# A change to a kernel

A Trainium2 kernel in Tile. Each change is traced through the code before it is run; then its result is given, and at the end why.

## The inputs

From the reference program:

~~~python
D_MODEL = 1024
BATCH = 1
SEQ = 1024
DEPTH = 2
N_MIXERS = 2
EXPAND = 2
E = EXPAND * D_MODEL
A_HEADS = 4
A_DH = E // A_HEADS
A_CONV = 4
QKV_BLOCK = 4
CHUNK = 64
B_CONV = 3
PLE_DIM = 256
N_A = (DEPTH + 1) // 2
N_B = DEPTH // 2
ALPHA = (2.0 * DEPTH) ** 0.25
BETA = (8.0 * DEPTH) ** -0.25
LN_EPS = 1e-5
GN_EPS = 1e-6
kernel_name = "hybrid_mlstm_shortconv_deepnorm"
_drawn_inputs = setup_inputs
def setup_inputs(seed: int = 0) -> dict:
    key = jax.random.key(seed)
    ks = jax.random.split(key, 24)
    nrm = jax.random.normal
    f32 = jnp.float32
    return {
        "x": nrm(ks[0], (BATCH, SEQ, D_MODEL), f32),
        "p": nrm(ks[1], (DEPTH, BATCH, SEQ, PLE_DIM), f32),
        "a_w_in": nrm(ks[2], (N_A, D_MODEL, 3 * E + 2 * A_HEADS), f32) * D_MODEL ** -0.5,
        "a_conv_w": nrm(ks[3], (N_A, A_CONV, E), f32) * A_CONV ** -0.5,
        "a_conv_b": 0.01 * nrm(ks[4], (N_A, E), f32),
        "a_w_q": nrm(ks[5], (N_A, E // QKV_BLOCK, QKV_BLOCK, QKV_BLOCK), f32) * QKV_BLOCK ** -0.5,
        "a_w_k": nrm(ks[6], (N_A, E // QKV_BLOCK, QKV_BLOCK, QKV_BLOCK), f32) * QKV_BLOCK ** -0.5,
        "a_w_v": nrm(ks[7], (N_A, E // QKV_BLOCK, QKV_BLOCK, QKV_BLOCK), f32) * QKV_BLOCK ** -0.5,
        "a_b_i": 0.1 * nrm(ks[8], (N_A, A_HEADS), f32),
        "a_b_f": jnp.linspace(3.0, 6.0, A_HEADS, dtype=f32)[None, :] + 0.1 * nrm(ks[9], (N_A, A_HEADS), f32),
        "a_gn_w": 1.0 + 0.02 * nrm(ks[10], (N_A, E), f32),
        "a_skip": 1.0 + 0.02 * nrm(ks[11], (N_A, E), f32),
        "a_w_out": nrm(ks[12], (N_A, E, D_MODEL), f32) * (E ** -0.5) * BETA,
        "b_w_in": nrm(ks[13], (N_B, D_MODEL, 4 * E), f32) * D_MODEL ** -0.5,
        "b_conv_w": nrm(ks[14], (N_B, B_CONV, E), f32) * B_CONV ** -0.5,
        "b_w_out": nrm(ks[15], (N_B, E, D_MODEL), f32) * (E ** -0.5) * BETA,
        "ln_g": 1.0 + 0.02 * nrm(ks[16], (DEPTH, D_MODEL), f32),
        "ln_b": 0.02 * nrm(ks[17], (DEPTH, D_MODEL), f32),
        "ple_w": nrm(ks[18], (DEPTH, PLE_DIM, D_MODEL), f32) * PLE_DIM ** -0.5,
        "ple_gate_w": nrm(ks[19], (DEPTH, D_MODEL, D_MODEL), f32) * D_MODEL ** -0.5,
    }
def setup_inputs(seed=0):
    import zlib
    import numpy as np
    out = dict(_drawn_inputs(seed))
    spreads = {}
    factors = {'a_conv_b': 8.0, 'a_b_i': 64.0, 'a_gn_w': 47.093, 'a_skip': 43.168}
    for name, (base, spread) in spreads.items():
        noise = np.random.default_rng([zlib.crc32(name.encode()), seed]).standard_normal(out[name].shape)
        drawn = base * np.exp(spread * noise) if base else spread * noise
        out[name] = __import__('jax').numpy.asarray(drawn.astype(out[name].dtype))
    for name, factor in factors.items():
        out[name] = (out[name] * factor).astype(out[name].dtype)
    return out
~~~

## The kernel

This version passes the check below.

~~~python
import math
from contextlib import ExitStack
import concourse.bass as bass
import concourse.tile as tile
from concourse import mybir
from concourse._compat import with_exitstack
F32 = mybir.dt.float32
F32R = mybir.dt.float32r
AF = mybir.ActivationFunctionType
ALU = mybir.AluOpType
P = 128
HALF = 512
SEQ = 1024
DM = 1024
E = 2048
HEADS = 4
CTH = 4
ALPHA = 4.0 ** 0.25
LN_EPS = 1e-5
GN_EPS = 1e-6
FAR = 1.0e30
SLOTS = 98
WARM = 10
GATE_WAITS = (1, 2, 3)
EARLY = "XXOXXO"
PACE = 2.2
AHEAD = {"load": 6, "split": 4}
ATTN = {"load": 4, "split": 2}
@with_exitstack
def trunk(ctx: ExitStack, tc: tile.TileContext, I, out: bass.AP):
    nc = tc.nc
    cp = ctx.enter_context(tc.tile_pool(name="const", bufs=1))
    sl = ctx.enter_context(tc.tile_pool(name="slots", bufs=SLOTS))
    sm = ctx.enter_context(tc.tile_pool(name="small", bufs=4))
    ps = ctx.enter_context(tc.tile_pool(name="psum", bufs=8, space=bass.MemoryType.PSUM))
    dr = ctx.enter_context(tc.tile_pool(name="scratch", bufs=1, space=bass.MemoryType.DRAM))
    count = [0]
    part = ["a"]
    def slot(dt=F32):
        count[0] += 1
        return sl.tile([P, HALF], dt, tag="s", name=f"{part[0]}_{count[0]}")
    def bank(dt=F32):
        count[0] += 1
        return ps.tile([P, HALF], dt, tag="p", name=f"P{part[0]}_{count[0]}")
    def small(shape, tag):
        count[0] += 1
        return sm.tile(shape, F32, tag=tag, name=f"{tag}{count[0]}")
    def const(shape, name):
        return cp.tile(shape, F32, name=name)
    mm = nc.tensor.matmul
    def split(src, hi_on, lo_on):
        hi, lo = slot(F32R), slot(F32R)
        if hi_on == "act":
            nc.scalar.copy(hi, src)
        else:
            nc.vector.tensor_copy(hi, src)
        (nc.vector if lo_on == "dve" else nc.gpsimd).tensor_tensor(
            out=lo, in0=src, in1=hi.bitcast(F32), op=ALU.subtract)
        return hi, lo
    def cols(j, n=P):
        return slice(j * n, (j + 1) * n)
    def three(acc, lhs, rhs, first, last):
        (lh, ll), (rh, rl) = lhs, rhs
        mm(acc, lh, rh, start=first, stop=False)
        mm(acc, lh, rl, start=False, stop=False)
        mm(acc, ll, rh, start=False, stop=last)
    xcdram = dr.tile([16, 2, P, HALF], F32, name="xcdram")
    ydram = dr.tile([16, 2, P, HALF], F32, name="ydram")
    mdram = dr.tile([32, P], F32, name="mdram")
    x2dram = dr.tile([8, 2, P, HALF], F32, name="x2dram")
    stream = []
    WA, WB = I["wa"], I["wb"]
    for h in range(HEADS):
        nx, no = 0, 0
        for what in EARLY + "O" * (CTH - EARLY.count("O")):
            if what == "X":
                stream += [("wx", WA[CTH * h + nx, j]) for j in range(2)]
                nx += 1
            else:
                for n in (1, 2):
                    stream += [("wa", WA[16 * n + CTH * h + no, j]) for j in range(2)]
                no += 1
    for h in range(2):
        for c in range(2):
            for k in range(16):
                if c == 0:
                    stream.append(("ya", ydram[k, h]))
                stream.append(("woa", I["woa"][cols(k), cols(c, HALF)]))
    for h in range(2):
        for c in range(8):
            stream += [("wga", I["wga"][c, j]) for j in range(2)]
    for c in range(16):
        for n in (1, 2, 3, 0):
            stream += [("wb", WB[16 * n + c, j]) for j in range(2)]
    for h in range(2):
        for c in range(2):
            for k in range(16):
                stream.append(("wob", I["wob"][cols(k), cols(c, HALF)]))
    for h in range(2):
        for c in range(8):
            stream += [("wgb", I["wgb"][c, j]) for j in range(2)]
    raws, splits = {}, {}
    pos = {"raw": 0, "split": 0, "take": 0}
    ahead = {"load": 4, "split": 2}
    def fetch_one(i):
        if i not in raws:
            raws[i] = slot()
            nc.sync.dma_start(raws[i], stream[i][1])
    def split_one(i):
        fetch_one(i)
        if i not in splits:
            splits[i] = split(raws[i], "act", "dve")
            raws[i] = None
    def prepare(n):
        while pos["split"] < min(pos["take"] + n, len(stream)):
            split_one(pos["split"])
            pos["split"] += 1
    def take(kind):
        i = pos["take"]
        assert stream[i][0] == kind, (stream[i][0], kind)
        prepare(1 + ahead["split"])
        pos["take"] += 1
        while pos["raw"] < min(i + 1 + ahead["load"], len(stream)):
            fetch_one(pos["raw"])
            pos["raw"] += 1
        got = splits[i]
        splits[i] = None
        return got
    def take2(kind):
        return [take(kind), take(kind)]
    def step(gen, n=1):
        return all([next(gen, "end") != "end" for _ in range(n)])
    def drain(gen):
        for _ in gen:
            pass
    xsplit = [[None] * 2 for _ in range(8)]
    def load_x(k, h):
        raw = slot()
        nc.sync.dma_start(raw, I["xt"][cols(k), cols(h, HALF)])
        xsplit[k][h] = split(raw, "act", "dve")
    part[0] = "start"
    warm = cp.tile([P, HALF], mybir.dt.bfloat16, name="warm")
    nc.vector.memset(warm, 0.0)
    acc = bank()
    for n in range(WARM):
        mm(acc, warm[:, :P], warm, start=(n == 0), stop=(n == WARM - 1))
    split_one(0)
    load_x(0, 0)
    split_one(2)
    for k in (1, 2, 3):
        load_x(k, 0)
    split_one(1)
    load_x(4, 0)
    split_one(3)
    for k in (5, 6, 7):
        load_x(k, 0)
    pos["split"] = 4
    cpack = const([P, sum(n for _, n in PACK)], "cpack")
    gpack = slot()[:, :320]
    where = {}
    for key, n in PACK:
        o = sum(m for _, m in PACK[:len(where)])
        where[key] = cpack[:, o:o + n]
    ident, mask = where["ident"], where["mask"]
    convw = where["convw"].rearrange("p (a b) -> p a b", b=4)
    wv = where["wv"].rearrange("p (a b c) -> p a b c", b=4, c=4)
    bconvw = where["bconvw"].rearrange("p (a b) -> p a b", b=3)
    convb, gnw, skip = (where[k] for k in ("convb", "gnw", "skip"))
    lng, lnb = (where[k].rearrange("p (a b) -> p a b", b=8) for k in ("lng", "lnb"))
    triu = gpack[:, 0:128]
    wk, wq = (gpack[:, 128 + 64 * n:192 + 64 * n].rearrange("p (a b c) -> p a b c", b=4, c=4) for n in range(2))
    wgt = gpack[:, 256:320].rearrange("p (k g) -> p k g", g=8)
    for k in range(8):
        load_x(k, 1)
        if k == 3:
            nc.sync.dma_start(cpack, I["cpack"])
            nc.sync.dma_start(gpack, I["gpack"])
    ones = const([P, P], "ones")
    nc.gpsimd.memset(ones, 1.0)
    mhalf = const([P, 4], "mhalf")
    nc.gpsimd.memset(mhalf, -0.5)
    identr = cp.tile([P, P], F32R, name="identr")
    mean = cp.tile([P, P], F32R, name="mean")
    onesr = cp.tile([P, P], F32R, name="onesr")
    qk = const([P, 4, 4, 4], "qk")
    wghl = cp.tile([P, 8, 16], F32R, name="wghl")
    def prepare_constants():
        nc.vector.tensor_copy(identr, ident)
        nc.vector.tensor_copy(onesr, ones)
        nc.vector.tensor_scalar(out=mean, in0=ones, scalar1=1.0 / DM, scalar2=None, op0=ALU.mult)
        prod = slot()[:, :256].rearrange("p (h a b c) -> p h a b c", h=4, b=4, c=4)
        for hd in range(HEADS):
            nc.vector.tensor_tensor(out=prod[:, hd], in0=wq[:, hd].unsqueeze(2).to_broadcast([P, 4, 4, 4]),
                                    in1=wk[:, hd].unsqueeze(1).to_broadcast([P, 4, 4, 4]), op=ALU.mult)
            nc.vector.tensor_reduce(out=qk[:, hd], in_=prod[:, hd], axis=mybir.AxisListType.X, op=ALU.add)
        nc.vector.tensor_scalar(out=qk, in0=qk, scalar1=512.0 ** -0.5, scalar2=None, op0=ALU.mult)
        nc.vector.tensor_copy(wghl[:, :, 0:8], wgt)
        nc.vector.tensor_tensor(out=wghl[:, :, 8:16], in0=wgt, in1=wghl[:, :, 0:8].bitcast(F32), op=ALU.subtract)
    def in_groups(ws, rhs, h, mid=None):
        accs = [bank() for _ in ws]
        for k in range(8):
            if k == 4 and mid is not None:
                mid()
            for acc, w in zip(accs, ws):
                hi, lo = w[k // 4]
                three(acc, (hi[:, cols(k % 4)], lo[:, cols(k % 4)]), rhs[k][h], k == 0, k == 7)
        return accs
    def in_group(w, rhs, h, mid=None):
        return in_groups([w], rhs, h, mid)[0]
    def transposed(parts):
        got = []
        for n in range(2):
            tp = bank(F32R)
            for j in range(4):
                nc.tensor.transpose(tp[:, cols(j)], parts[j][n], identr)
            got.append(tp.bitcast(F32))
        return got
    G = {}
    def gates():
        grow = [slot()[:16, :], slot()[:16, :]]
        for h in range(2):
            acc = bank()[:16, :]
            for k in range(8):
                for n in range(2):
                    mm(acc, wghl[:, k, :], xsplit[k][h][n], start=(k == 0 and n == 0), stop=(k == 7 and n == 1))
            nc.scalar.activation(grow[h], acc, AF.Identity, bias=where["bif"][:16, 0:1])
        yield
        gp = bank()
        for t in range(8):
            nc.tensor.transpose(gp[:, t * 16:(t + 1) * 16], grow[t // 4][:, cols(t % 4)], ident[:16, :16])
        gpv = gp[:, :128].rearrange("p (t g) -> p t g", g=16)
        gt = const([P, 8, 8], "gt")
        nc.vector.tensor_copy(gt, gpv[:, :, 0:8])
        nc.vector.tensor_tensor(out=gt, in0=gt, in1=gpv[:, :, 8:16], op=ALU.add)
        gi, gf = gt[:, :, 0:4], gt[:, :, 4:8]
        shp = [P, 8, 4]
        nabs, e1, u, lf = (const(shp, n) for n in ("nabs", "e1", "u1", "lf"))
        nc.vector.scalar_tensor_tensor(out=nabs, in0=gf, scalar=-1.0, in1=gf, op0=ALU.mult, op1=ALU.min)
        nc.scalar.activation(e1, nabs, AF.Exp)
        nc.vector.tensor_scalar(out=u, in0=e1, scalar1=1.0, scalar2=None, op0=ALU.add)
        ln = const(shp, "ln")
        nc.scalar.activation(ln, u, AF.Ln)
        du = const(shp, "du")
        nc.vector.scalar_tensor_tensor(out=du, in0=u, scalar=-1.0, in1=e1, op0=ALU.add, op1=ALU.subtract)
        nc.vector.reciprocal(u, u)
        nc.vector.tensor_tensor(out=du, in0=du, in1=u, op=ALU.mult)
        nc.vector.tensor_tensor(out=ln, in0=ln, in1=du, op=ALU.subtract)
        nc.vector.scalar_tensor_tensor(out=lf, in0=gf, scalar=0.0, in1=ln, op0=ALU.min, op1=ALU.subtract)
        yield
        ap_ = bank()
        lf2 = lf.rearrange("p t h -> p (t h)")
        mm(ap_[:, 0:32], triu, lf2, start=True, stop=True)
        mm(ap_[:, 32:64], ones, lf2, start=True, stop=True)
        at = const([P, 2, 8, 4], "at")
        nc.vector.tensor_copy(at.rearrange("p a t h -> p (a t h)"), ap_[:, :64])
        aloc, tot = at[:, 0], at[:, 1]
        b = const(shp, "bs")
        nc.vector.tensor_tensor(out=b, in0=gi, in1=aloc, op=ALU.subtract)
        yield
        bp = bank()
        nc.tensor.transpose(bp[:32, :P], b.rearrange("p t h -> p (t h)"), ident)
        br = slot()[:32, :P]
        nc.vector.tensor_copy(br, bp[:32, :P])
        cm = slot()[:32, :P]
        nc.vector.tensor_tensor_scan(out=cm, data0=br, data1=br, initial=-3.0e38, op0=ALU.max, op1=ALU.max)
        yield
        clp = bank()
        mm(clp[:, :32], cm[:, P - 1:P].to_broadcast([32, P]), ident[:32, :32], start=True, stop=True)
        cl = const([P, 8, 4], "cl")
        nc.vector.tensor_copy(cl.rearrange("p t h -> p (t h)"), clp[:, :32])
        mst = const([P, 8, 4], "mst")
        nc.vector.memset(mst[:, 0, :], 0.0)
        for h in range(HEADS):
            nc.vector.tensor_tensor_scan(out=mst[:, 1:8, h], data0=cl[:, 0:7, h], data1=tot[:, 0:7, h],
                                         initial=0.0, op0=ALU.max, op1=ALU.add)
        ws = const(shp, "ws")
        nc.vector.tensor_tensor(out=ws, in0=b, in1=tot, op=ALU.add)
        et = const([P, 8, 8, 4], "et")
        for j in range(1, 8):
            if j >= 2:
                nc.vector.tensor_tensor(out=et[:, j, 0:j - 1, :], in0=et[:, j - 1, 0:j - 1, :],
                                        in1=tot[:, j - 1:j, :].to_broadcast([P, j - 1, 4]), op=ALU.add)
            nc.vector.tensor_copy(et[:, j, j - 1, :], ws[:, j - 1, :])
        yield
        msp = bank()
        mm(msp[:32, :1], mst[0:1].rearrange("p t h -> p (t h)"), ones[0:1, 0:1], start=True, stop=True)
        msc = const([32, 1], "msc")
        nc.vector.tensor_copy(msc, msp[:32, :1])
        mrow = slot()[:32, :P]
        nc.vector.tensor_scalar(out=mrow, in0=cm, scalar1=msc[:, 0:1], scalar2=None, op0=ALU.max)
        nc.sync.dma_start(mdram, mrow)
        yield
        mtp = bank()
        nc.tensor.transpose(mtp[:, :32], mrow, ident[:32, :32])
        mj = const(shp, "mj")
        nc.vector.tensor_tensor(out=mj.rearrange("p t h -> p (t h)"), in0=mtp[:, :32],
                                in1=aloc.rearrange("p t h -> p (t h)"), op=ALU.add)
        expnm = const(shp, "expnm")
        nc.scalar.activation(expnm, mj, AF.Exp, scale=-1.0)
        G.update(b=b, et=et, expnm=expnm)
    def taps(dst, src, before, weights, n):
        for d in range(1, n):
            tap = weights[:, n - 1 - d:n - d]
            nc.vector.scalar_tensor_tensor(out=dst[:, d:], in0=src[:, :HALF - d], scalar=tap,
                                           in1=dst[:, d:], op0=ALU.mult, op1=ALU.add)
            if before is not None:
                nc.vector.scalar_tensor_tensor(out=dst[:, :d], in0=before[:, HALF - d:], scalar=tap,
                                               in1=dst[:, :d], op0=ALU.mult, op1=ALU.add)
    for hd in range(HEADS):
        part[0] = "xm"
        xm = [[None] * 2 for _ in range(CTH)]
        xc = [[None] * 2 for _ in range(CTH)]
        vt = [[None] * 4 for _ in range(2)]
        qt = [[None] * 4 for _ in range(2)]
        def mix(dst, c, src, w):
            for o in range(4):
                if c == 0:
                    dst[o] = slot()
                    nc.scalar.activation(dst[o], src, AF.Copy, scale=w[:, c, o:o + 1])
                else:
                    nc.vector.scalar_tensor_tensor(out=dst[o], in0=src, scalar=w[:, c, o:o + 1], in1=dst[o],
                                                   op0=ALU.mult, op1=ALU.add)
        def conv(c, h, acc):
            ct = CTH * hd + c
            m = slot()
            nc.scalar.copy(m, acc)
            xm[c][h] = m
            cv = slot()
            nc.scalar.activation(cv, acc, AF.Identity, bias=convb[:, ct:ct + 1], scale=convw[:, ct, 3:4])
            yield 0
            taps(cv, m, xm[c][0] if h else None, convw[:, ct, :], 4)
            yield 2.2
            sg = slot()
            nc.scalar.activation(sg, cv, AF.Sigmoid)
            mix(vt[h], c, m, wv[:, hd])
            if h:
                xm[c] = None
            m = None
            yield 2.65 if c else 0
            nc.vector.tensor_tensor(out=sg, in0=cv, in1=sg, op=ALU.mult)
            nc.sync.dma_start(xcdram[ct, h], sg)
            cv = None
            yield 0.6
            hi, lo = slot(F32R), slot(F32R)
            nc.scalar.copy(hi, sg)
            mix(qt[h], c, sg, qk[:, hd])
            yield 2.65 if c else 0
            nc.gpsimd.tensor_tensor(out=lo, in0=sg, in1=hi.bitcast(F32), op=ALU.subtract)
            xc[c][h] = hi, lo
        work = []
        credit = [0.0]
        def advance():
            gen = work.pop(0)
            cost = next(gen, None)
            if cost is not None:
                work.insert(min(1, len(work)), gen)
            return cost or 0.0
        def tick():
            credit[0] = min(credit[0], 0.0) + PACE
            while work and credit[0] > 0:
                credit[0] -= advance()
        def start_conv(c, h, acc):
            cv = conv(c, h, acc)
            next(cv)
            work.append(cv)
        side = gates() if hd == 0 else iter(())
        place = [0]
        def between():
            if place[0] not in GATE_WAITS:
                step(side)
            place[0] += 1
            tick()
        ahead.update(AHEAD)
        v = []
        def finish_values(h):
            parts = []
            for o in range(4):
                parts.append(split(vt[h][o], "act", "dve"))
                vt[h][o] = None
                if o % 2:
                    yield 1.2
            for j in range(4):
                th, tl = transposed([(hi[:, cols(j)], lo[:, cols(j)]) for hi, lo in parts])
                hi, lo = slot(F32R), slot(F32R)
                nc.scalar.copy(hi, th)
                nc.scalar.copy(lo, tl)
                v.append((hi, lo))
                yield 1.2
        def queries(h):
            q = []
            for o in range(4):
                q.append(split(qt[h][o], "act", "dve"))
                qt[h][o] = None
                if o % 2:
                    yield 1.2
            state[h] = q, maxima(h), slot()
        def maxima(h):
            m = slot()
            src = mdram.rearrange("(t h) p -> h t p", h=HEADS)[hd, 4 * h:4 * h + 4, :]
            nc.sync.dma_start(m.rearrange("p (t c) -> p t c", c=P), src.unsqueeze(0).to_broadcast([P, 4, P]))
            return m
        def decay(h, s, m):
            d = slot()
            for j in range(max(s - 4 * h, 0), 4):
                jb = 4 * h + j
                if jb == s:
                    nc.vector.scalar_tensor_tensor(out=d[:, cols(j)], in0=m[:, cols(j)],
                                                   scalar=G["b"][:, s, hd:hd + 1], in1=mask,
                                                   op0=ALU.subtract, op1=ALU.add)
                    nc.scalar.activation(d[:, cols(j)], d[:, cols(j)], AF.Exp, scale=-1.0)
                else:
                    nc.scalar.activation(d[:, cols(j)], m[:, cols(j)], AF.Exp, scale=-1.0,
                                         bias=G["et"][:, jb, s, hd:hd + 1])
            return d
        def scores(h, s, q):
            lo = P * max(s - 4 * h, 0)
            acc = bank()
            for c in range(CTH):
                xh, xl = xc[c][s // 4]
                three(acc[:, lo:], (xh[:, cols(s % 4)], xl[:, cols(s % 4)]),
                      (q[c][0][:, lo:], q[c][1][:, lo:]), c == 0, c == CTH - 1)
            return acc
        def weigh(h, s, sc, d, pacc):
            lo = P * max(s - 4 * h, 0)
            nc.vector.tensor_tensor(out=d[:, lo:], in0=sc[:, lo:], in1=d[:, lo:], op=ALU.mult)
            ph, pl = slot(F32R), slot(F32R)
            nc.scalar.copy(ph[:, lo:], d[:, lo:])
            nc.vector.tensor_tensor(out=pl[:, lo:], in0=d[:, lo:], in1=ph[:, lo:].bitcast(F32), op=ALU.subtract)
            if s == 0:
                nc.gpsimd.tensor_copy(pacc, d)
            else:
                nc.gpsimd.tensor_tensor(out=pacc[:, lo:], in0=pacc[:, lo:], in1=d[:, lo:], op=ALU.add)
            return ph, pl
        hnt = [[None] * 4 for _ in range(2)]
        def norm(h, num, pacc):
            dn = bank()
            for j in range(4):
                mm(dn[:, cols(j, 4)], pacc[:, cols(j)], ones[:, :4], start=True, stop=True)
            mv = small([P, 4, 2], "mv")
            for j in range(4):
                st = small([P, 6], "st")
                nc.vector.bn_stats(st, num[j])
                nc.vector.bn_aggr(mv[:, j, :], st)
            dd = small([P, 4], "dd")
            nc.vector.tensor_copy(dd, dn[:, :16].rearrange("p (j c) -> p j c", c=4)[:, :, 0])
            r = small([P, 4], "r")
            nc.vector.scalar_tensor_tensor(out=r, in0=dd, scalar=-1.0, in1=dd, op0=ALU.mult, op1=ALU.max)
            nc.vector.tensor_tensor(out=r, in0=r, in1=G["expnm"][:, 4 * h:4 * h + 4, hd], op=ALU.max)
            nc.vector.reciprocal(r, r)
            t = small([P, 4], "t")
            nc.vector.tensor_tensor(out=t, in0=r, in1=r, op=ALU.mult)
            nc.vector.tensor_tensor(out=t, in0=t, in1=mv[:, :, 1], op=ALU.mult)
            nc.vector.tensor_scalar(out=t, in0=t, scalar1=GN_EPS, scalar2=None, op0=ALU.add)
            rs = small([P, 4], "rs")
            nc.gpsimd.tensor_tensor(out=rs, in0=t, in1=mhalf, op=ALU.pow)
            nc.vector.tensor_tensor(out=rs, in0=rs, in1=r, op=ALU.mult)
            nb = small([P, 4], "nb")
            nc.vector.scalar_tensor_tensor(out=nb, in0=mv[:, :, 0], scalar=-1.0, in1=rs, op0=ALU.mult, op1=ALU.mult)
            hns = []
            for j in range(4):
                hn = slot()
                nc.scalar.activation(hn, num[j], AF.Identity, bias=nb[:, j:j + 1], scale=rs[:, j:j + 1])
                hns.append(hn)
            yield
            hls = [split(hn, "act", "dve") for hn in hns]
            yield
            hns = None
            for c in range(CTH):
                th, tl = transposed([(hi[:, cols(c)], lo[:, cols(c)]) for hi, lo in hls])
                hnt[h][c] = slot()
                nc.scalar.copy(hnt[h][c], th)
                nc.vector.tensor_tensor(out=hnt[h][c], in0=tl, in1=hnt[h][c], op=ALU.add)
                yield
        items = [(0, s) for s in range(4)] + [(1, s) for s in range(8)]
        state = {}
        pend = []
        def lead():
            h, s = items[len(pend)]
            q, m, pacc = state[h]
            d = decay(h, s, m)
            sc = scores(h, s, q)
            pend.append(weigh(h, s, sc, d, pacc))
        def project_gates(c, mid):
            wo = take2("wa")
            wz = take2("wa")
            for h in range(2):
                so, sz = slot(), slot()
                acc = in_group(wo, xsplit, h, mid)
                nc.scalar.activation(so, acc, AF.Sigmoid)
                mid()
                acc = in_group(wz, xsplit, h, mid)
                nc.scalar.activation(sz, acc, AF.Sigmoid)
                nc.vector.tensor_tensor(out=sz, in0=acc, in1=sz, op=ALU.mult)
                held.append((c, h, so, sz))
                mid()
        def apply_gates(c, h, so, sz):
            ct = CTH * hd + c
            x = slot()
            nc.sync.dma_start(x, xcdram[ct, h])
            nc.vector.scalar_tensor_tensor(out=so, in0=hnt[h][c], scalar=gnw[:, ct:ct + 1], in1=so,
                                           op0=ALU.mult, op1=ALU.mult)
            nc.vector.scalar_tensor_tensor(out=so, in0=x, scalar=skip[:, ct:ct + 1], in1=so,
                                           op0=ALU.mult, op1=ALU.add)
            nc.vector.tensor_tensor(out=sz, in0=sz, in1=so, op=ALU.mult)
            nc.sync.dma_start(ydram[ct, h], sz)
        held = []
        nx, no = 0, 0
        if hd == 0:
            ws = [take2("wx"), take2("wx")]
            accs = in_groups(ws, xsplit, 0)
            start_conv(0, 0, accs[0])
            start_conv(1, 0, accs[1])
            prepare_constants()
            tick()
            accs = in_groups(ws, xsplit, 1, tick)
            tick()
            start_conv(0, 1, accs[0])
            start_conv(1, 1, accs[1])
            tick()
            step(side)
            tick()
            nx = 2
        for what in EARLY[nx:]:
            if what == "X":
                part[0] = "xm"
                w = take2("wx")
                for h in range(2):
                    acc = in_group(w, xsplit, h, between)
                    between()
                    start_conv(nx, h, acc)
                nx += 1
                if nx == CTH:
                    work += [finish_values(0), queries(0)]
                    last = finish_values(1)
            else:
                part[0] = "oz"
                project_gates(no, between)
                no += 1
        while work:
            advance()
        drain(side)
        ahead.update(ATTN)
        part[0] = "at"
        work += [last, queries(1)]
        lead()
        lead()
        num = None
        side = iter(())
        for i, (h, s) in enumerate(items):
            tick()
            if i == 3:
                while work:
                    advance()
            if i not in (2, 3) and len(pend) < len(items):
                lead()
            if s == 0:
                num = [bank() for _ in range(4)]
            ph, pl = pend[i]
            pend[i] = None
            for j in range(max(s - 4 * h, 0), 4):
                three(num[j], (ph[:, cols(j)], pl[:, cols(j)]), v[s], s == 0, s == 4 * h + j)
            if i >= 4:
                step(side)
            if i >= 9:
                prepare(i - 6)
            if s == 4 * h + 3:
                drain(side)
                side = norm(h, num, state[h][2])
                step(side)
                if h == 0:
                    lead()
                    lead()
        part[0] = "oz"
        if hd == HEADS - 1:
            ahead.update(load=16, split=3)
        def settle():
            if not step(side) and held:
                apply_gates(*held.pop(0))
        for c in range(no, CTH):
            project_gates(c, settle)
        drain(side)
        for item in held:
            apply_gates(*item)
    def summed(total, x):
        if not total:
            total.append(x)
        elif len(total) == 1:
            total.append(slot())
            nc.gpsimd.tensor_tensor(out=total[1], in0=total[0], in1=x, op=ALU.add)
        else:
            nc.gpsimd.tensor_tensor(out=total[1], in0=total[1], in1=x, op=ALU.add)
    def project(h, ysp, wkind, residual, r, total):
        ysplit = [None] * 16
        for c in range(2):
            res = []
            acc = [bank() for _ in range(4)]
            for k in range(16):
                if c == 0:
                    ysplit[k] = ysp(k)
                wh, wl = take(wkind)
                if k == 8:
                    for t in range(4):
                        x = slot()
                        nc.sync.dma_start(x, residual(4 * c + t, h))
                        res.append(x)
                for t in range(4):
                    three(acc[t], (wh[:, cols(t)], wl[:, cols(t)]), ysplit[k], k == 0, k == 15)
                if c == 1:
                    ysplit[k] = None
                yield
            for t in range(4):
                nc.vector.scalar_tensor_tensor(out=res[t], in0=res[t], scalar=ALPHA, in1=acc[t],
                                               op0=ALU.mult, op1=ALU.add)
                r.append(res[t])
                summed(total, res[t])
    def summed_rows(stationary, x):
        parts = split(x, "act", "dve")
        yield
        acc = bank()
        for n in range(2):
            mm(acc, stationary, parts[n], start=(n == 0), stop=(n == 1))
        return acc
    def layer_norm(layer, h, r, total, x, xs):
        mu = yield from summed_rows(mean, total[1])
        squares = []
        for k in range(8):
            nc.vector.tensor_tensor(out=r[k], in0=r[k], in1=mu, op=ALU.subtract)
            sq = slot()
            nc.scalar.activation(sq, r[k], AF.Square)
            summed(squares, sq)
            if k % 2:
                yield
        for _ in range(3):
            yield
        var = bank()
        for j in range(4):
            mm(var[:, cols(j, 4)], squares[1][:, cols(j)], ones[:, :4], start=True, stop=True)
        rt = small([P, 4], "rt")
        nc.vector.tensor_scalar(out=rt, in0=var[:, :16].rearrange("p (j c) -> p j c", c=4)[:, :, 0],
                                scalar1=1.0 / DM, scalar2=LN_EPS, op0=ALU.mult, op1=ALU.add)
        nc.gpsimd.tensor_tensor(out=rt, in0=rt, in1=mhalf, op=ALU.pow)
        diag = slot()
        nc.vector.tensor_tensor(out=diag.rearrange("p (j c) -> p j c", c=P),
                                in0=ident.unsqueeze(1).to_broadcast([P, 4, P]),
                                in1=rt.unsqueeze(2).to_broadcast([P, 4, P]), op=ALU.mult)
        for _ in range(2):
            yield
        rs = yield from summed_rows(onesr, diag)
        yield
        for k in range(8):
            nc.vector.tensor_tensor(out=r[k], in0=r[k], in1=rs, op=ALU.mult)
            nc.scalar.activation(r[k], r[k], AF.Identity, bias=lnb[:, layer, k:k + 1], scale=lng[:, layer, k:k + 1])
            x[k][h] = r[k]
            xs[k][h] = split(r[k], "act", "dve")
            r[k] = None
            yield
    def ple_operands(layer, pw, pt, deeper):
        todo = [(pw, I["plew"][layer, cols(k), cols(c, HALF)]) for k in range(2) for c in range(2)]
        todo += [(pt[0], I["pt"][layer, cols(k), cols(0, HALF)]) for k in range(2)]
        for n, (dst, src) in enumerate(todo):
            raw = slot()
            nc.sync.dma_start(raw, src)
            yield
            dst.append(split(raw, "act", "dve"))
            ahead["split"] += deeper
            ahead["load"] += deeper
    def second_pt(layer, pt):
        for k in range(2):
            raw = slot()
            nc.sync.dma_start(raw, I["pt"][layer, cols(k), cols(1, HALF)])
            yield
            pt[1].append(split(raw, "act", "dve"))
            yield
    def grid(n, m):
        return [[None] * m for _ in range(n)]
    def both_halves(layer, ysp, wkind, residual, late, early):
        x, xs = grid(8, 2), grid(8, 2)
        rs, totals = [[], []], [[], []]
        for n, _ in enumerate(project(0, ysp(0), wkind, residual, rs[0], totals[0])):
            if n == 29:
                early()
        side = layer_norm(layer, 0, rs[0], totals[0], x, xs)
        for n, _ in enumerate(project(1, ysp(1), wkind, residual, rs[1], totals[1])):
            if n % 2:
                step(side)
            if n >= 20:
                step(late)
        drain(side)
        drain(late)
        return x, xs, layer_norm(layer, 1, rs[1], totals[1], x, xs)
    def gated(layer, wkind, x, xs, pw, pt, side, emit):
        more = second_pt(layer, pt)
        for h in range(2):
            for c in range(8):
                w = take2(wkind)
                acc = in_group(w, xs, h, lambda: step(side))
                step(side)
                step(more)
                pp = bank()
                for k in range(2):
                    wh, wl = pw[2 * k + c // 4]
                    three(pp, (wh[:, cols(c % 4)], wl[:, cols(c % 4)]), pt[h][k], k == 0, k == 1)
                step(side)
                sg = slot()
                nc.scalar.activation(sg, acc, AF.Sigmoid)
                nc.vector.tensor_tensor(out=sg, in0=pp, in1=sg, op=ALU.mult)
                nc.vector.tensor_tensor(out=sg, in0=sg, in1=x[c][h], op=ALU.add)
                emit(c, h, sg)
            drain(side)
    part[0] = "outa"
    ahead.update(load=16, split=4)
    pw, pt = [], ([], [])
    x1, x1s, side = both_halves(0, lambda h: lambda k: take("ya"), "woa",
                                lambda k, h: I["xt"][cols(k), cols(h, HALF)],
                                ple_operands(0, pw, pt, 0), lambda: None)
    ahead.update(load=4, split=2)
    part[0] = "ga"
    x2s = grid(8, 2)
    def keep(c, h, x2):
        nc.sync.dma_start(x2dram[c, h], x2)
        x2s[c][h] = split(x2, "act", "dve")
    gated(0, "wga", x1, x1s, pw, pt, side, keep)
    part[0] = "b"
    yb = grid(16, 2)
    for c in range(16):
        w = take2("wb")
        cg = []
        for h in range(2):
            acc = in_group(w, x2s, h)
            g = slot()
            nc.scalar.copy(g, acc)
            cg.append(g)
        w = take2("wb")
        cv = []
        for h in range(2):
            acc = in_group(w, x2s, h)
            nc.vector.tensor_tensor(out=cg[h], in0=acc, in1=cg[h], op=ALU.mult)
            u = slot()
            nc.vector.tensor_scalar(out=u, in0=cg[h], scalar1=bconvw[:, c, 2:3], scalar2=None, op0=ALU.mult)
            taps(u, cg[h], cg[0] if h else None, bconvw[:, c, :], 3)
            cv.append(u)
        w = take2("wb")
        for h in range(2):
            acc = in_group(w, x2s, h)
            sz = slot()
            nc.scalar.activation(sz, acc, AF.Sigmoid)
            nc.vector.tensor_tensor(out=sz, in0=acc, in1=sz, op=ALU.mult)
            nc.vector.tensor_tensor(out=cv[h], in0=cv[h], in1=sz, op=ALU.mult)
        w = take2("wb")
        for h in range(2):
            acc = in_group(w, x2s, h)
            nc.vector.tensor_tensor(out=cv[h], in0=acc, in1=cv[h], op=ALU.mult)
            yb[c][h] = cv[h]
    part[0] = "outb"
    ybs = []
    def split_yb(n):
        while len(ybs) < min(n, 32):
            h, k = divmod(len(ybs), 16)
            ybs.append(split(yb[k][h], "act", "dve"))
            yb[k][h] = None
    def take_yb(h):
        def get(k):
            i = 16 * h + k
            split_yb(i + 1 if k == 15 else i + 2)
            got = ybs[i]
            ybs[i] = None
            return got
        return get
    ahead.update(load=6, split=3)
    pw, pt = [], ([], [])
    x3, x3s, side = both_halves(1, take_yb, "wob", lambda k, h: x2dram[k, h],
                                ple_operands(1, pw, pt, 1), lambda: split_yb(18))
    part[0] = "gb"
    gated(1, "wgb", x3, x3s, pw, pt, side,
          lambda c, h, x: nc.sync.dma_start(out[cols(c), cols(h, HALF)], x))
PACK = [("ident", 128), ("mask", 128), ("convw", 64), ("convb", 16), ("gnw", 16), ("skip", 16),
        ("wv", 64), ("bconvw", 48), ("lng", 16), ("lnb", 16), ("bif", 1)]
def _layout(inputs):
    import numpy as np
    a = {k: np.asarray(v) for k, v in inputs.items()}
    c = np.ascontiguousarray
    def stationary(w):
        k, n = w.shape
        t = w.reshape(2, 4, P, n // P, P)
        return c(t.transpose(3, 0, 2, 1, 4).reshape(n // P, 2, P, HALF))
    def per_channel(v):
        return c(v.reshape(v.shape[0] // P, P).T)
    win = a["a_w_in"][0]
    f = np.float32
    idx = np.arange(P)
    def flat(v):
        return v.reshape(P, -1)
    def channels_first(v, n):
        return flat(v.reshape(n, 16, P).transpose(2, 1, 0))
    def mixes(v):
        return flat(v.reshape(HEADS, P, 4, 4).transpose(1, 0, 2, 3))
    order = np.arange(E).reshape(HEADS, P, CTH).transpose(0, 2, 1).reshape(-1)
    bif = np.zeros((P, 1), f)
    bif[0:4, 0] = a["a_b_i"][0]
    bif[4:8, 0] = a["a_b_f"][0]
    small = {
        "ident": np.eye(P, dtype=f),
        "mask": np.where(idx[:, None] <= idx[None, :], f(0), f(FAR)).astype(f),
        "convw": channels_first(a["a_conv_w"][0][:, order], 4),
        "convb": per_channel(a["a_conv_b"][0][order]),
        "gnw": per_channel(a["a_gn_w"][0][order]),
        "skip": per_channel(a["a_skip"][0][order]),
        "wv": mixes(a["a_w_v"][0]),
        "bconvw": channels_first(a["b_conv_w"][0], 3),
        "lng": per_channel(a["ln_g"].reshape(-1)),
        "lnb": per_channel(a["ln_b"].reshape(-1)),
        "bif": bif,
    }
    triu = (idx[:, None] <= idx[None, :]).astype(f)
    wgt = flat(win[:, 3 * E:].reshape(8, P, 8).transpose(1, 0, 2))
    return {
        "xt": c(a["x"][0].T),
        "pt": c(a["p"][:, 0].transpose(0, 2, 1)),
        "wa": stationary(win[:, :3 * E].reshape(DM, 3, E)[:, :, order].reshape(DM, 3 * E)),
        "cpack": c(np.concatenate([small[k] for k, _ in PACK], axis=1)),
        "gpack": c(np.concatenate([triu, mixes(a["a_w_k"][0]), mixes(a["a_w_q"][0]), wgt], axis=1)),
        "woa": c(a["a_w_out"][0][order]),
        "wga": stationary(a["ple_gate_w"][0]),
        "wb": stationary(a["b_w_in"][0]),
        "wob": c(a["b_w_out"][0]),
        "wgb": stationary(a["ple_gate_w"][1]),
        "plew": c(a["ple_w"]),
    }
def build(arrays):
    import concourse.bacc as bacc
    nc = bacc.Bacc("TRN2", target_bir_lowering=False, num_devices=1)
    I = {k: nc.dram_tensor(k, v.shape, mybir.dt.from_np(v.dtype), kind="ExternalInput").ap()
         for k, v in arrays.items()}
    out = nc.dram_tensor("out", (DM, SEQ), F32, kind="ExternalOutput").ap()
    with tile.TileContext(nc) as tc:
        trunk(tc, I, out)
    return nc
def kernel(**inputs):
    from concourse.bass_utils import run_bass_kernel_spmd
    arrays = _layout(inputs)
    nc = build(arrays)
    r = run_bass_kernel_spmd(nc, [arrays], core_ids=[0])
    return r.results[0]["out"].T.reshape(1, SEQ, DM)
~~~

## The check

Each version is built for the chip and then run in the instruction-level simulator with its race detector on. The run must end, and the outputs must be finite and agree with the reference within bounds. A version can fail by a data race, a semaphore race, a deadlock, NaN or inf, wrong values, a read of memory that it has not written, or a refusal by the build. The simulator fills memory that was never written with NaN and refuses most reads of bytes that still belong to an earlier tile. Tile gives a tile its slot at its first write; tiles of one tag take their slots in the order in which the code first writes them, while other ready work may be reordered; a deadlock over slots is found when the kernel is built.

## Change 1, to the kernel above

~~~diff
--- before.py
+++ after.py
@@ -22,10 +22,11 @@
 SLOTS = 98
 WARM = 10
 GATE_WAITS = (1, 2, 3)
-EARLY = "XXOXXO"
-PACE = 2.2
-AHEAD = {"load": 6, "split": 4}
-ATTN = {"load": 4, "split": 2}
+EARLY = "XXXOXO"
+PACE = 2.6
+SETTLE = 3
+AHEAD = {"load": 4, "split": 2}
+LATE = {"load": 4, "split": 2}
 @with_exitstack
 def trunk(ctx: ExitStack, tc: tile.TileContext, I, out: bass.AP):
     nc = tc.nc
@@ -115,14 +116,16 @@
         while pos["split"] < min(pos["take"] + n, len(stream)):
             split_one(pos["split"])
             pos["split"] += 1
+    def fetch(n):
+        while pos["raw"] < min(pos["take"] + n, len(stream)):
+            fetch_one(pos["raw"])
+            pos["raw"] += 1
     def take(kind):
         i = pos["take"]
         assert stream[i][0] == kind, (stream[i][0], kind)
         prepare(1 + ahead["split"])
         pos["take"] += 1
-        while pos["raw"] < min(i + 1 + ahead["load"], len(stream)):
-            fetch_one(pos["raw"])
-            pos["raw"] += 1
+        fetch(ahead["load"])
         got = splits[i]
         splits[i] = None
         return got
@@ -316,7 +319,7 @@
             for o in range(4):
                 if c == 0:
                     dst[o] = slot()
-                    nc.scalar.activation(dst[o], src, AF.Copy, scale=w[:, c, o:o + 1])
+                    nc.vector.tensor_scalar(out=dst[o], in0=src, scalar1=w[:, c, o:o + 1], scalar2=None, op0=ALU.mult)
                 else:
                     nc.vector.scalar_tensor_tensor(out=dst[o], in0=src, scalar=w[:, c, o:o + 1], in1=dst[o],
                                                    op0=ALU.mult, op1=ALU.add)
@@ -331,20 +334,19 @@
             taps(cv, m, xm[c][0] if h else None, convw[:, ct, :], 4)
             yield 2.2
             sg = slot()
-            nc.scalar.activation(sg, cv, AF.Sigmoid)
+            nc.scalar.activation(sg, cv, AF.Silu)
             mix(vt[h], c, m, wv[:, hd])
             if h:
                 xm[c] = None
             m = None
-            yield 2.65 if c else 0
-            nc.vector.tensor_tensor(out=sg, in0=cv, in1=sg, op=ALU.mult)
+            yield 2.65 if c else 1.4
             nc.sync.dma_start(xcdram[ct, h], sg)
             cv = None
             yield 0.6
             hi, lo = slot(F32R), slot(F32R)
             nc.scalar.copy(hi, sg)
             mix(qt[h], c, sg, qk[:, hd])
-            yield 2.65 if c else 0
+            yield 2.65 if c else 1.4
             nc.gpsimd.tensor_tensor(out=lo, in0=sg, in1=hi.bitcast(F32), op=ALU.subtract)
             xc[c][h] = hi, lo
         work = []
@@ -432,15 +434,17 @@
                 nc.gpsimd.tensor_tensor(out=pacc[:, lo:], in0=pacc[:, lo:], in1=d[:, lo:], op=ALU.add)
             return ph, pl
         hnt = [[None] * 4 for _ in range(2)]
-        def norm(h, num, pacc):
+        def close(num, j, mv):
+            x = slot()
+            nc.scalar.copy(x, num[j])
+            num[j] = x
+            st = small([P, 6], "st")
+            nc.vector.bn_stats(st, x)
+            nc.vector.bn_aggr(mv[:, j, :], st)
+        def norm(h, num, pacc, mv):
             dn = bank()
             for j in range(4):
                 mm(dn[:, cols(j, 4)], pacc[:, cols(j)], ones[:, :4], start=True, stop=True)
-            mv = small([P, 4, 2], "mv")
-            for j in range(4):
-                st = small([P, 6], "st")
-                nc.vector.bn_stats(st, num[j])
-                nc.vector.bn_aggr(mv[:, j, :], st)
             dd = small([P, 4], "dd")
             nc.vector.tensor_copy(dd, dn[:, :16].rearrange("p (j c) -> p j c", c=4)[:, :, 0])
             r = small([P, 4], "r")
@@ -456,15 +460,15 @@
             nc.vector.tensor_tensor(out=rs, in0=rs, in1=r, op=ALU.mult)
             nb = small([P, 4], "nb")
             nc.vector.scalar_tensor_tensor(out=nb, in0=mv[:, :, 0], scalar=-1.0, in1=rs, op0=ALU.mult, op1=ALU.mult)
-            hns = []
+            yield
+            hls = []
             for j in range(4):
-                hn = slot()
-                nc.scalar.activation(hn, num[j], AF.Identity, bias=nb[:, j:j + 1], scale=rs[:, j:j + 1])
-                hns.append(hn)
-            yield
-            hls = [split(hn, "act", "dve") for hn in hns]
-            yield
-            hns = None
+                nc.vector.tensor_scalar(out=num[j], in0=num[j], scalar1=rs[:, j:j + 1], scalar2=nb[:, j:j + 1],
+                                        op0=ALU.mult, op1=ALU.add)
+                hls.append(split(num[j], "act", "dve"))
+                num[j] = None
+            for _ in range(SETTLE):
+                yield
             for c in range(CTH):
                 th, tl = transposed([(hi[:, cols(c)], lo[:, cols(c)]) for hi, lo in hls])
                 hnt[h][c] = slot()
@@ -530,46 +534,49 @@
                     start_conv(nx, h, acc)
                 nx += 1
                 if nx == CTH:
-                    work += [finish_values(0), queries(0)]
-                    last = finish_values(1)
+                    work += [finish_values(0), queries(0), queries(1)]
             else:
                 part[0] = "oz"
+                if no == EARLY.count("O") - 1:
+                    ahead.update(load=0, split=0)
                 project_gates(no, between)
                 no += 1
         while work:
             advance()
         drain(side)
-        ahead.update(ATTN)
         part[0] = "at"
-        work += [last, queries(1)]
+        work += [finish_values(1)]
+        lead()
         lead()
         lead()
         num = None
         side = iter(())
         for i, (h, s) in enumerate(items):
-            tick()
-            if i == 3:
-                while work:
-                    advance()
-            if i not in (2, 3) and len(pend) < len(items):
+            if i >= 3:
+                tick()
+            while i == 7 and work:
+                advance()
+            if len(pend) < len(items):
                 lead()
             if s == 0:
                 num = [bank() for _ in range(4)]
+                mv = small([P, 4, 2], "mv")
             ph, pl = pend[i]
             pend[i] = None
             for j in range(max(s - 4 * h, 0), 4):
                 three(num[j], (ph[:, cols(j)], pl[:, cols(j)]), v[s], s == 0, s == 4 * h + j)
+            if s >= 4 * h:
+                close(num, s - 4 * h, mv)
             if i >= 4:
                 step(side)
+            if i == 7:
+                ahead.update(LATE)
+                fetch(3)
             if i >= 9:
-                prepare(i - 6)
+                prepare(i - 8)
             if s == 4 * h + 3:
                 drain(side)
-                side = norm(h, num, state[h][2])
-                step(side)
-                if h == 0:
-                    lead()
-                    lead()
+                side = norm(h, num, state[h][2], mv)
         part[0] = "oz"
         if hd == HEADS - 1:
             ahead.update(load=16, split=3)
~~~

### Trace

1. The diff in order.
 - Constants: `EARLY`, `PACE`, `AHEAD`; `ATTN` goes, `SETTLE` and `LATE` come.
 - `take`: prefetching moves into `fetch(n)` (tag "s").
 - `mix`: the c == 0 product moves to VectorE.
 - `conv`: `AF.Silu` replaces Sigmoid and a multiply; costs change.
 - `close`/`norm`: each `num` bank is copied to a slot when finished; statistics move there; normalising is in place.
 - Early loop: `queries(1)` is queued, prefetch goes to 0 before the last O.
 - Attention loop: three leads, one lead per trip, `finish_values(1)` in the trips, `fetch(3)` at i = 7, `prepare(i - 8)` from i = 9.

2. Does the weight stream still match? `stream` is built from the same `EARLY`, so "XXXOXO" gives X,X,X,O,X,O and two more O. The consumer takes two X first for `hd == 0`, then `EARLY[2:]` = "XOXO". `no` ends at 2, and `range(no, CTH)` takes the rest. The assertion on `kind` holds. `fetch(ahead["load"])` runs after `pos["take"] += 1`, the old bound `i + 1 + load`. With load = split = 0, `prepare(1)` still splits the tile taken. Closed.

3. Are the gates computed before use? One explicit step precedes the loop. The X of c = 2 covers places 0..3 and steps only at 0; the first O covers places 4..11. The sixth step writes `mdram` and the seventh fills `G`, both inside that O. `queries` is queued after the next X, so both `maxima` calls read written DRAM.

4. Generator order. `advance` alternates the first two entries. For hd ≥ 1, ticks worth 2.6 empty the queue by tick 7 of the first O. In the next X, conv(3,0) is left with credit -0.25 and its tail. The queue is then conv(3,0), conv(3,1), `finish_values(0)`, `queries(0)`, `queries(1)`. During the last O:
 - tick 2 ends conv(3,0);
 - tick 3 begins `finish_values(0)`, after every `vt[0]` write;
 - tick 6 ends conv(3,1);
 - tick 8 makes the last values of half 0 and begins `queries(1)`; credit ends at -1.0.
 `qt[1]` is complete before `queries(1)` starts. Conv with c = 0 leads in every alternation, so `dst[o] = slot()` precedes the accumulation. Closed.

5. New operands. `tensor_scalar` with `scalar1=w[:, c, o:o + 1]` is an fp32 [P,1] pointer scalar. In `norm`, `rs` and `nb` are both fp32, so they share one dtype, as the Trainium skill's Vector-engine page requires for two pointer scalars. Inputs and outputs are SBUF slots. `Silu` is in the skill's ScalarE function list; `cv` already holds the convolution and its bias, so `Silu(cv)` equals cv·sigmoid(cv). What the simulator's own `Silu` does is not shown.

6. `close`. For h = 0, trip i = s finishes column block j = s: `three(..., s == 4 * h + j)` stops the group, then `close(num, s - 4 * h, mv)` copies it and replaces `num[j]`. Later trips use j from `s - 4h` upward, so no matmul addresses the replacement. All four columns of `mv` are written by i = 3 (h = 0) and i = 11 (h = 1). `norm` receives its own list and `mv`, so the new `num` at i = 4 does not disturb it.

7. Values. `finish_values(1)` supplies `v[4..7]`; `v[4]` is first used at i = 8. Credit at i = 3 is 1.6: two advances, both splits. At i = 4 it is 1.8: j = 0,1. At i = 5 it is 2.0: j = 2,3. `while i == 7 and work` is a backstop. Closed.

8. Slots, limit 98. At attention start: xsplit 32, xc 16, held 8, v 8, vt[1] 4, q 16, maxima 2 = 86. Three leads leave 2·3 pairs plus one pacc: 93. The fourth lead at i = 0 puts d at 94, then its scores end q[0] and m is finished; 86 after it. After `three` and `close`, trips end at 85, 87, 88. At i = 3 the splits add 4 (92), the lead peaks at 95, and the trip ends at 93.

9. At i = 4, j = 0,1 add 4: 97. Lead 7's d makes 98; its scores are the last to read `xc[c][0]` and end 8 slots before ph, pl are written, which make 92. Is that a deadlock? The next matmuls, `three(num[j], ... pend[4] ..., v[0])`, need no slot. Their operands exist and their num banks come after lead 7's score bank, which needs no slot either. They run and release four slots, pend[4]'s pair and v[0]'s; 98 fits. `norm`'s dn matmuls also release pacc[0]. The trip ends at 86. No cycle.

10. At i = 5, j = 2 reaches 88; j = 3's transposes end the 8 part slots before its copies are written: 82. The lead and consumption, which also ends v[1], leave 80. `norm`'s four in-place splits add one each net, peak 85, end 84. At i = 6 the lead peaks at 87 and the trip ends at 82; at i = 7 it peaks at 85 and that trip's `three` leaves 80.

11. At i = 7 `fetch(3)` makes 83. The three raws fit, and the matmuls of pend[8] (v[4] written, no slot needed) free four. Then d for item 11 fits; its scores end q[1] (8) and `xc[c][1]` (8). From there `prepare(1..3)` and the hnt slots have ample room.

12. Before attention: at tick 8 of the last O the count is xsplit 32, xc 16, vt[1] 4, qt[1] 4, parts 8, v 8, q 8, held 8 = 88; at earlier ticks the live weights (at most 8) replace values not yet made. At the first O about 76. For hd = 0 the credit may shift by a tick: if three advances fall at i = 3, i = 4 reaches 99 while storing j = 2. There the scores, the num banks and pend[4]'s matmuls again need no slot, so it drains.

13. PSUM, 8 banks. At i = 4 the four old num banks have all been copied out. At the tightest point a transposed pair (2), a score (1), new num (4) and dn (1) make 8. Score and transposed banks are read into existing or freed slots. The old code kept num through `norm`; the new one keeps it shorter.

14. Norm timing. Yields are 1 + `SETTLE` 3 + 4, so steps i = 4..11 and the drain at 11 finish `hnt[0]`. For h = 1, `settle` steps `norm` to its end before popping `held`, so `apply_gates` finds both hnt halves. The last head's load of 16 reaches at most ya 0..7, written by heads 0 and 1.

15. Weighing. No ordering, name or operand fault was found. The riskiest place is slot pressure at i = 4, at 98 in trace order; it is closed by lead 7's scores, which end the 8 slots of `xc[c][0]` without taking a slot. `Silu` in the simulator leaves smaller doubt. The forecast is a pass, with a build deadlock as the leading alternative.

Verdict before the run: it passes the check (chance of passing: 77 in 100).

### Result

The version passed the check.

## Why change 1 passed

A near version deadlocked:

~~~text
DeadlockException: Deadlock detected!
Tile at_305_1486 (needed by I-1488, InstTensorCopy from kernel.py::385) is waiting for a slot of tag 's' of pool 'slots' (bufs=98); all of that tag's slots are held by at_269_1357, at_270_1358, at_271_1361, at_272_1362, at_273_1365, at_274_1366, at_275_1369, at_276_1370, at_285_1412, at_286_1413, at_287_1416, at_288_1417, at_289_1420, at_290_1421, at_291_1424, at_292_1425, at_299_1469, at_300_1470, at_301_1473, oz_120_492, oz_121_493, oz_131_600, oz_132_601, oz_137_611, oz_138_612, oz_139_618, oz_140_619, oz_191_924, oz_192_925, oz_194_955, oz_195_956, oz_198_1004, oz_199_1005, oz_201_1019, oz [cut]
[cut]
~~~

From that version to this one (the hunks that bear on the fault; 7 others are left out):

~~~diff
--- before.py
+++ after.py
@@ -23,8 +23,9 @@
 WARM = 10
 GATE_WAITS = (1, 2, 3)
-EARLY = "XXOXXOO"
-PACE = 2.2
-AHEAD = {"load": 6, "split": 4}
-ATTN = {"load": 4, "split": 2}
+EARLY = "XXXOXO"
+PACE = 2.6
+SETTLE = 3
+AHEAD = {"load": 4, "split": 2}
+LATE = {"load": 4, "split": 2}
 @with_exitstack
 def trunk(ctx: ExitStack, tc: tile.TileContext, I, out: bass.AP):
@@ -531,8 +535,9 @@
                 nx += 1
                 if nx == CTH:
-                    work += [finish_values(0), queries(0)]
-                    last = finish_values(1)
+                    work += [finish_values(0), queries(0), queries(1)]
             else:
                 part[0] = "oz"
+                if no == EARLY.count("O") - 1:
+                    ahead.update(load=0, split=0)
                 project_gates(no, between)
                 no += 1
@@ -540,7 +545,7 @@
             advance()
         drain(side)
-        ahead.update(ATTN)
         part[0] = "at"
-        work += [last, queries(1)]
+        work += [finish_values(1)]
+        lead()
         lead()
         lead()
@@ -548,27 +553,29 @@
         side = iter(())
         for i, (h, s) in enumerate(items):
-            tick()
-            if i == 3:
-                while work:
-                    advance()
-            if i not in (2, 3) and len(pend) < len(items):
+            if i >= 3:
+                tick()
+            while i == 7 and work:
+                advance()
+            if len(pend) < len(items):
                 lead()
             if s == 0:
                 num = [bank() for _ in range(4)]
+                mv = small([P, 4, 2], "mv")
             ph, pl = pend[i]
             pend[i] = None
             for j in range(max(s - 4 * h, 0), 4):
                 three(num[j], (ph[:, cols(j)], pl[:, cols(j)]), v[s], s == 0, s == 4 * h + j)
+            if s >= 4 * h:
+                close(num, s - 4 * h, mv)
             if i >= 4:
                 step(side)
+            if i == 7:
+                ahead.update(LATE)
+                fetch(3)
             if i >= 9:
-                prepare(i - 6)
+                prepare(i - 8)
             if s == 4 * h + 3:
                 drain(side)
-                side = norm(h, num, state[h][2])
-                step(side)
-                if h == 0:
-                    lead()
-                    lead()
+                side = norm(h, num, state[h][2], mv)
         part[0] = "oz"
         if hd == HEADS - 1:
~~~

The place where this could most easily break is the 98 slots of tag "s" when attention begins. `held` entries are freed only by `apply_gates`, which runs after the attention loop, so every early O pins four slots throughout.

In the near version "XXOXXOO" pinned 12, and `AHEAD = {"load": 6, "split": 4}` left 4 split pairs and 2 raws unused, 10 more. With xsplit 32, xc 16, v 8, q[0] 8, one maxima tile, vt[1] 4 and qt[1] 4, that makes 95 before the first lead. `work += [last, queries(1)]` then put both sets of split pairs into the loop. The stuck InstTensorCopy is likely `nc.scalar.copy(hi, th)` in `finish_values(1)`. The listed holders include runs of `at_` pairs, likely those splits, and many `oz_` tiles.

Now two early O pin 8, and `ahead.update(load=0, split=0)` before the last O lets its four takes use up the prefetch. With `queries(1)` finished earlier, attention starts at 86. Where trace order reaches 98, at i = 4, the scores of lead 7 need no slot and end the 8 slots of `xc[c][0]`.

The rule, from the message and the check: a first write waits for a slot, and the build refuses if no holder can be released. Which edge closed the near version's cycle is not printed.

On a chip. No chip run of this version is shown, and a pass in the simulator leaves that open.

The trace in hindsight. The forecast was right. Steps 8 to 11 decided it: 86 at attention start, 93 after three leads, 97 after j = 0,1 at i = 4, and a peak of 98 at lead 7's d that its scores release. The counts 86, 93 and 97 recount correctly, as do the credits of steps 4 and 7. Step 12's 88 is not exact: it leaves out the maxima tile that `queries(0)` writes at that tick, and it counts the 8 parts together with the last value pair, which by step 10 is written after they end; the sum stays below 98 either way. Its "about 76" and its one-tick shift for the first head were estimates; the pass settles that neither blocks the build. The simulator's `Silu`, left open in step 5, agreed within the check's bounds. The near version's deadlock shows that the alternative named in step 15 was a real risk.

To carry over. When work or prefetch is moved ahead of a phase that shares one slot tag, add up what stays live through the whole phase, such as `held` tiles and unused weight splits, and check that at each peak some operation needing no slot can release one.
